# A change to a kernel

A Trainium2 kernel in raw Bass. Each change is traced through the code before it is run; then its result is given, and at the end why.

## The inputs

From the reference program:

~~~python
D_MODEL = 1024
BATCH = 1
SEQ = 512
DEPTH = 1
LRU_WIDTH = 1024
LRU_BLOCKS = 16
LRU_BLOCK_W = LRU_WIDTH // LRU_BLOCKS
CONV_WIDTH = 4
LRU_C = 8.0
HEAD_DIM = 64
N_Q_HEADS = 16
N_KV_HEADS = 4
Q_PER_KV = N_Q_HEADS // N_KV_HEADS
ATTN_WIDTH = N_Q_HEADS * HEAD_DIM
KV_WIDTH = N_KV_HEADS * HEAD_DIM
WINDOW = 128
BLOCK = 128
ROPE_THETA = 10000.0
D_FF = 2816
MACARON_SCALE = 0.5
NORM_EPS = 1e-6
MASK_VALUE = -1e30
IN_WIDTH = 2 * LRU_WIDTH + ATTN_WIDTH + 2 * KV_WIDTH + 2 * D_MODEL
IN_SPLITS = (
    LRU_WIDTH,
    2 * LRU_WIDTH,
    2 * LRU_WIDTH + ATTN_WIDTH,
    2 * LRU_WIDTH + ATTN_WIDTH + KV_WIDTH,
    2 * LRU_WIDTH + ATTN_WIDTH + 2 * KV_WIDTH,
    2 * LRU_WIDTH + ATTN_WIDTH + 2 * KV_WIDTH + D_MODEL,
)
DEPTH_2 = 2
GRID_W = 64
CTX_LEN = 256
N_EVEN = (DEPTH_2 + 1) // 2
N_ODD = DEPTH_2 // 2
EPS = 1e-6
FOURIER_GROUPS = 4
FOURIER_GROUP_DIM = 128
FOURIER_WIDTH = FOURIER_GROUPS * FOURIER_GROUP_DIM
CONV_GROUPS = 4
CONV_WIDTH_2 = 512
CONV_K = 3
def setup_inputs(seed=0):
    out = dict(first_inputs(seed))
    for name, value in second_inputs(seed + 1).items():
        if name != "x":
            out[name + "_2"] = value
    return out
def setup_inputs(seed=0):
    import zlib
    import numpy as np
    out = dict(_drawn_inputs(seed))
    spreads = {}
    factors = {'lru_b_a': 8.0,
     'lru_b_x': 8.0,
     'attn_sinks': 4.373,
     'ffn2_post_g': 2.977,
     'ctx_2': 4.66,
     'b_mod_2': 4.467,
     'norm_mix_g_2': 6.726,
     'norm_ffn_g_2': 35.295,
     'q_norm_g_2': 64.0,
     'k_norm_g_2': 64.0,
     'sink_logit_2': 8.0,
     'b_router_g_2': 64.0,
     'b_router_e_2': 64.0}
    for name, (base, spread) in spreads.items():
        noise = np.random.default_rng([zlib.crc32(name.encode()), seed]).standard_normal(out[name].shape)
        drawn = base * np.exp(spread * noise) if base else spread * noise
        out[name] = __import__('jax').numpy.asarray(drawn.astype(out[name].dtype))
    for name, factor in factors.items():
        out[name] = (out[name] * factor).astype(out[name].dtype)
    return out
~~~

## The kernel

This version passes the check below. Parts that the changes do not touch are left out, as marked.

~~~python
from contextlib import ExitStack
import numpy as np
import concourse.bass as bass
from concourse import mybir
F32 = mybir.dt.float32
F32R = mybir.dt.float32r
I32 = mybir.dt.int32
U32 = mybir.dt.uint32
ACT = mybir.ActivationFunctionType
ALU = mybir.AluOpType
AX = mybir.AxisListType
P = 128
D = 1024
KT = D // P
S = 512
C = 256
# ... lines 17 to 23 left out
NE = 32
NG = 4
EF = 512
MB = 64
NBMAX = -(-2 * SC // MB) + NE
TABW = NBMAX + 1
CONV1 = 4
LRU_C = 8.0
SLOT = FT * P
# ... lines 33 to 45 left out
ROUTE = NG + NE
TT = SC // P
LT = S // P
# ... lines 49 to 52 left out
MOD_TILES = 6 * D // P
MOD_SPLIT, MOD_SWITCH = 2 * MOD_TILES - 15, 3
MOD_OF = {1: [2 * t for t in range(MOD_SPLIT)],
# ... lines 56 to 60 left out
def dense_plan():
    rounds, loads, plan, at = 1, 0, {}, {"w": 0, "d": 0}
    for name, chunks, n in DENSE:
        kind = "d" if name.startswith("down") else "w"
# ... lines 65 to 72 left out
CONSTS = [("ident", 128), ("ones", 128), ("swap1", 128), ("swap2", 128), ("headsum", 128), ("before", 128),
          ("mask1", 256), ("mask2", 384), ("eps", 1), ("half", 1), ("gdesc", NG), ("edesc", NE), ("head", 4 * P), ("tri_lt", NE), ("tri_le", NE), ("count", max(TABW, MB)), ("spread", MB), ("tok", 2 * TT), ("thr", 16)]
# ... lines 75 to 84 left out
def program(nc, d):
    ctx = ExitStack()
    with ctx:
        def sb(name, shape, dt=F32):
            return ctx.enter_context(nc.sbuf_tensor(name, shape, dt))
        def sem(name):
            return ctx.enter_context(nc.semaphore(name))
        plan = dense_plan()
        BIG = 22560
        with ExitStack() as plain:
            def shared(name, n):
                return plain.enter_context(nc.sbuf_tensor(name, [P, n], F32))
            slot = [shared(f"slot{s}", SLOT) for s in range(2)]
            ar_u = shared("ar_u", KT * SC)
            ar_f = shared("ar_f", KT * S)
            cxt_s = shared("cxt", KT * C)
            big = shared("big", BIG)
            tabs = shared("tabs", 4 * S)[:, :].rearrange("p (a t) -> p a t", a=4)
# ... lines 103 to 121 left out
        tmp = sb("tmp", [P, 4, S])
# ... lines 123 to 138 left out
        f = ar_f[:, :].rearrange("p (k t) -> p k t", k=KT)
        hx = u_split[:, KT * S:KT * S + 2 * PIECE]
        hi_ring = [w_high[:, 0, :], w_high[:, 1, :], hx[:, 0:PIECE], hx[:, PIECE:2 * PIECE]]
        mslot = [tabs[:, 2 * h:2 * h + 2, :].rearrange("p a t -> p (a t)") for h in range(2)]
        crow = tmp[:, 2:4, :].rearrange("p a t -> p (a t)")
        rope1, rope2 = (tabs[:, 0, :], tabs[:, 1, :]), (tabs[:, 2, :], tabs[:, 3, :])
# ... lines 145 to 162 left out
        pT1 = [part(work_at + sm_n, [4, 4, P]), tmp[:, :, :].rearrange("p b (i q) -> p b i q", i=4)]
# ... lines 164 to 180 left out
        rec2 = tmp[:, 0, :].rearrange("p (i q) -> p i q", i=4)
# ... lines 182 to 192 left out
        ffn_ring = [w_high[:, h, :] for h in range(2)]
        dft = part(24 * SC + TT * 2 * P, [DFT_AT["c_lat"][0]])
        csd = dft[:, 0:2 * P]
        c_ctx = dft[:, 2 * P:2 * P + 2 * C].rearrange("p (l t) -> p l t", l=2)
        s_ctx = dft[:, 2 * P + 2 * C:2 * P + 4 * C].rearrange("p (l t) -> p l t", l=2)
        c_lat = ar_f[:, 0:4 * S].rearrange("p (l t) -> p l t", l=4)
        s_lat = tmp[:, :, :]
# ... lines 200 to 205 stand in the diff
        hsil = part(m0 + 2 * D, [EF])
        hmul = part(m0 + 2 * D + EF, [EF])
        hT = part(m0 + 3 * D, [EF // P, MB])
        ysb = part(m0 + 3 * D + EF, [EF])
        yrows = [[part((2 * t + x) * D, [D]) for x in range(2)] for t in range(TT)]
        row_bufs = [xg] + [part(m0 + 4 * D + EF + n * D, [D]) for n in range(2)]
        rt = m0 + 7 * D + EF
        lg = part(rt, [TT, ROUTE])
        lgT = part(m0 + D, [SC])
        ge = part(rt + 216, [TT, NG])
        gsel = part(rt + 240, [TT, NG])
        ecand = part(rt + 264, [TT, NE])
        elog = part(rt + 456, [TT, NE])
        oh = [part(rt + 648 + 192 * n, [TT, NE]) for n in range(2)]
        both = part(rt + 1032, [TT, NE])
        rank = part(rt + 1224, [TT, NE])
        over = part(rt + 1416, [TT, NE])
# ... lines 223 to 229 left out
        at_place = part(m0 + 2 * D, [2 * TT, P])
        in_block = part(m0 + 2 * D + 2 * TT * P, [2 * TT, TABW])
# ... lines 232 to 236 left out
        exp_i = sb("exp_i", [1, TABW + 1], I32)
        two_banks = [ctx.enter_context(nc.psum_tensor(f"bank{2 * i}_{2 * i + 1}", [P, 1024], F32)) for i in range(2)]
        bank = [two_banks[i // 2][:, (i % 2) * 512:(i % 2 + 1) * 512] for i in range(4)]
        bank += [ctx.enter_context(nc.psum_tensor(f"bank{i}", [P, 512], F32)) for i in range(4, 8)]
        loaded = sem("loaded")
        small_loaded, dft_loaded = sem("small_loaded"), sem("dft_loaded")
        wload = [sem(f"wload{s}") for s in range(2)]
        full = [sem(f"full{j}") for j in range(4)]
        free = [sem(f"free{j}") for j in range(4)]
        phase_done = sem("phase_done")
        mod_load = [sem(f"mod_load{h}") for h in range(2)]
        mod_done, crow_loaded, crow_ready, tabs_loaded = (sem(n) for n in ("mod_done", "crow_loaded", "crow_ready", "tabs_loaded"))
        an_ready, lat_ready, vh_ready, v_ready = (sem(n) for n in ("an_ready", "lat_ready", "vh_ready", "v_ready"))
        sqk_ready, pair_ready, pair_summed = (sem(n) for n in ("sqk_ready", "pair_ready", "pair_summed"))
        sqd_ready, acc_ready = (sem(n) for n in ("sqd_ready", "acc_ready"))
        silu_ready, scaled_ready = sem("silu_ready"), sem("scaled_ready")
        sq_ready, ssum_ready, std_ready, u_ready = (sem(n) for n in ("sq_ready", "ssum_ready", "std_ready", "u_ready"))
        cond_ready, cxt_loaded, csq_ready = sem("cond_ready"), sem("cxt_loaded"), sem("csq_ready")
        wh_ready, wh_used, wl_ready = sem("wh_ready"), sem("wh_used"), sem("wl_ready")
        mh_ready, mu_ready, mx_ready = (sem(n) for n in ("mh_ready", "mu_ready", "mx_ready"))
        un_ready, ah_ready, act_ready = (sem(n) for n in ("un_ready", "ah_ready", "act_ready"))
        xc_ready, roped = sem("xc_ready"), sem("roped")
        lin_full, lin_free = sem("lin_full"), sem("lin_free")
        gx_ready, decay_ready, msq_ready, mult_ready = (sem(n) for n in ("gx_ready", "decay_ready", "msq_ready", "mult_ready"))
        rcol_full, rcol_ready = sem("rcol_full"), sem("rcol_ready")
        gate_ready = sem("gate_ready")
        rope_full, rope_free = sem("rope_full"), sem("rope_free")
        qsq_ready, qsum_full, qstd_ready, qn_ready = (sem(n) for n in ("qsq_ready", "qsum_full", "qstd_ready", "qn_ready"))
        s_full, s_evac, max_ready = (sem(n) for n in ("s_full", "s_evac", "max_ready"))
        exp_ready, t_full, t_evac = (sem(n) for n in ("exp_ready", "t_full", "t_evac"))
        rec_ready, rec_full, rec_copied, o_full, o_evac = (sem(n) for n in ("rec_ready", "rec_full", "rec_copied", "o_full", "o_evac"))
        ac_full, ac_ready, dft_full, dft_evac = (sem(n) for n in ("ac_full", "ac_ready", "dft_full", "dft_evac"))
        mrg_ready = sem("mrg_ready")
        routing = {n: sem(n) for n in ("lg_full", "lg_copied", "logits", "gexp_in", "gexp", "eexp_in", "eexp", "onehot", "counts", "nblk", "starts", "cmp",
                                       "exp_row", "expert", "ranks", "tab_in", "tab_full", "table",
                                       "xt_tr", "xt_cp", "xt_out", "y_last", "got0", "got1", "sum_ready", "sum_tr", "sum_read")}
        moe = [routing | {n: sem(f"{n}_{l}") for n in
                          ("gathered", "xt_full", "xt_ready", "gate_full",
# ... lines 275 to 280 stand in the diff
        TILES_OF = [TT, LT]
        EARLY_ROWS = 3
        class Phase:
            def __init__(self, eng):
                self.eng, self.n = eng, 0
            def end(self):
                self.n += 1
                self.eng.drain().then_inc(phase_done, 1)
                self.eng.wait_ge(phase_done, 4 * self.n)
        UNITS = 4 * KT
        def unit(second, U):
            n, kv, i = U // 8, U // 4 % 2, U % 4
            lo, hi = max(n - 1, 0), (min(n + 1, LT - 1) if second else n) + 1
            return 4 * kv + i, n, kv, lo, hi, (lo - n + 1) * P, hi - lo + (2 if second else 0)
# ... lines 295 to 317 left out
        def mods_in_down(n):
            left = len(MOD_OF[n]) - sum(MOD_ROUND[n])
            return [left // (KT - 1) + (T < left % (KT - 1)) if T < KT - 1 else 0 for T in range(KT)]
        @block.sync
        def _(sp):
            for dst, src in ((lat[:, :, :], d["x"]), (vecs[:, :], d["vecs"]), (consts[:, :], d["consts"])):
                sp.dma_start(dst, src).then_inc(loaded, 16)
            def stream(name, its):
                r0, l0, c0 = plan[name]
                with sp.Fori(0, its) as i:
                    for s in range(2):
                        sp.wait_ge(full[2 * s + 1], r0 + i)
                        sp.dma_start(slot[s][:, 0:CHUNK],
                                     d["w"][bass.ds(c0 + 2 * i + s, 1)].rearrange("a p n -> (a p) n")).then_inc(wload[s], 16)
            def stream_down(name):
                r0, l0, c0 = plan[name]
                with sp.Fori(0, 2) as i:
                    for t in range(4):
                        s = t % 2
                        if t < 2:
                            sp.wait_ge(full[2 * s + 1], r0 + i)
                        else:
                            sp.wait_ge(full[2 * s], r0 + i + 1)
                        sp.dma_start(slot[s][:, :],
                                     d["wd"][bass.ds(c0 + 4 * i + t, 1)].rearrange("a p n -> (a p) n")).then_inc(wload[s], 16)
            def stream_paired(name, its):
                r0, l0, c0 = plan[name]
                with sp.Fori(0, its) as i:
                    for s in range(2):
                        if s == 0:
                            sp.wait_ge(full[1], r0)
                        sp.wait_ge(full[3], r0 + 2 * i - 1 + s)
                        sp.dma_start(slot[s][:, 0:CHUNK],
                                     d["w"][bass.ds(c0 + 2 * i + s, 1)].rearrange("a p n -> (a p) n")).then_inc(wload[s], 16)
            def stream_experts(l):
                q = moe[l]
                w1 = d["w1"].rearrange("l e (p h k) f -> (l e) h p k f", h=2, p=P)
# ... lines 355 to 388 stand in the diff
            stream("gu2", 11)
            stream_down("down2")
            stream_paired("even_in", 4)
            stream_paired("even_out", 2)
            stream_experts(0)
            stream("q2", 2)
            stream_paired("kv2", 1)
            stream("wo", 2)
            stream_experts(1)
            for t in range(LT):
                sp.wait_ge(moe[1]["sum_read"], TT + t + 1)
                sp.dma_start(d["out"][:, :, t * P:(t + 1) * P], lat[:, :, t * P:(t + 1) * P]).then_inc(stored, 16)
            sp.wait_ge(stored, 16 * LT)
        @block.tensor
        def _(pe):
            phase = Phase(pe)
            norms = [0]
            def dense(name, its, rhs, after=None):
                r0, l0, _ = plan[name]
                with pe.Fori(0, its) as i:
                    for j in range(4):
# ... lines 410 to 413 left out
                        for k in range(KT):
                            w = slot[s][:, (j % 2) * KT * P + k * P:(j % 2) * KT * P + (k + 1) * P]
# ... lines 416 to 420 left out
            def split_products(out, piece, low, high, ready, first, last, free_piece=True, low_ready=None):
# ... lines 422 to 431 left out
                for k in range(n):
                    mm = nc.tensor.matmul(out, piece[1][k], high[k], start=False, stop=(last and k == n - 1))
# ... lines 434 to 440 left out
            def opening(J, r0, w0, piece):
# ... lines 442 to 446 left out
                for k in range(KT):
                    pe.wait_ge(v_ready, KT * J + k + 1)
                    last = k == KT - 1
                    for j in range(3):
# ... lines 451 to 453 left out
                        if last:
                            mm.then_inc(wh_used, 1)
                        if j < 2:
                            mm = nc.tensor.matmul(bank[j][:, :], wl[k], uh[k], start=False, stop=last)
                            if last:
# ... lines 459 to 467 left out
            def gate_up(n, J):
# ... lines 469 to 480 left out
                with pe.Fori(1, GU_ROUNDS) as i:
# ... lines 482 to 491 left out
            def split_dense(name, its, w0, parts, ready, rings=ffn_ring):
                with pe.Fori(0, its) as i:
                    split_round(name, i, w0, parts, ready, rings)
            def down(n):
                r0, _, _ = plan[f"down{n}"]
                w0 = PIECES_BEFORE[n]
                with pe.Fori(0, 2) as i:
                    for t in range(4):
                        j = (0, 2, 1, 3)[t]
                        pe.wait_ge(free[j], r0 + i)
                        for p in range(DOWN_PIECES):
                            q = 4 * GU_ROUNDS + DOWN_PIECES * t + p
                            s, at, ring = ffn_piece(q)
                            w = w0 + q + 1 + i * (4 * DOWN_PIECES)
                            pe.wait_ge(wh_ready, w)
                            ks = range(at.start // P, at.stop // P)
                            pe.wait_ge(act_ready, FT * (n - 1) + ks.stop)
                            piece = tiles_of(hi_ring[ring], len(ks)), tiles_of(w_low[s][:, at], len(ks))
                            mm = split_products(bank[j][:, :], piece, [act_low[:, k, :] for k in ks], [act_high[:, k, :] for k in ks],
                                                None, p == 0, p == DOWN_PIECES - 1, low_ready=lambda: pe.wait_ge(wl_ready, w))
                        mm.then_inc(full[j], 1)
# ... lines 513 to 517 left out
            def paired(name, its, low, high, ready):
                r0, _, _ = plan[name]
                w0 = PIECES_BEFORE[name]
                with pe.Fori(0, its) as i:
# ... lines 522 to 547 left out
            def ffn(n, J):
                gate_up(n, J)
                down(n)
                output_sum(2 * n - 1)
            def att_scores(second, U):
                x, n, kv, lo, hi, _, per = unit(second, U)
# ... lines 554 to 556 left out
                for s in range(2):
                    h = slice(64 * s, 64 * s + 64)
                    mm = nc.tensor.matmul(bank[2 + s][:, 0:(hi - lo) * P], q[h, x, n * P:(n + 1) * P], k[h, kv, lo * P:hi * P],
# ... lines 560 to 592 left out
            def att_values(second, G):
                U = 4 * G + 3
                x, n, kv, lo, hi, _, per = unit(second, U)
# ... lines 596 to 600 left out
                for y in range(per):
                    tile = lo + y if y < hi - lo else LT + y - (hi - lo)
# ... lines 603 to 606 left out
            def moe_layer(l):
# ... lines 608 to 628 left out
                for j in range(nt):
                    mm = nc.tensor.matmul(bank[4][0:NE, 0:2], both[:, j, :], ones[:, 0:2], start=(j == 0), stop=(j == nt - 1))
                mm.then_inc(q["counts"], 1)
                pe.wait_ge(q["nblk"], l + 1)
                nc.tensor.matmul(bank[5][:, 0:NE], nbb[0:NE, :], const("tri_lt")[0:NE, :], start=True, stop=True)
                nc.tensor.matmul(bank[6][0:NE, 0:2], const("tri_le")[0:NE, :], nbb[0:NE, 0:2], start=True, stop=True)
                nc.tensor.matmul(bank[7][0:2, TABW:TABW + 2], nbb[0:NE, 0:2], ones[0:NE, 0:2], start=True, stop=True).then_inc(q["starts"], 1)
                pe.wait_ge(q["cmp"], l + 1)
                nc.tensor.matmul(bank[6][0:2, 64:64 + TABW], ones[0:NE, 0:2], cmpb[0:NE, 0:TABW], start=True, stop=True).then_inc(q["exp_row"], 1)
                for t in range(nt):
                    for j in range(t + 1):
                        mm = nc.tensor.matmul(bank[3][:, t * NE:(t + 1) * NE], ones if j < t else const("before"), both[:, j, :],
# ... lines 641 to 647 left out
                            mm = nc.tensor.matmul(bank[2][:, 0:TABW], at_place[:, x, :], in_block[:, x, :],
                                                  start=(x == 0), stop=(x == 2 * nt - 1))
                        mm.then_inc(q["tab_full"], 1)
                lo, hi = slice(0, MB), slice(MB, 2 * MB)
                def spread_x(b):
                    pe.wait_ge(q["gathered"], 16 * (b + 1))
                    nc.tensor.matmul(bank[2][:, 0:MB], xg[lo, 0:D:KT], ident[lo, lo], start=True, stop=True)
# ... lines 655 to 684 stand in the diff
                    pe.wait_ge(q["h_ready"], b + 1)
                    nc.tensor.matmul(bank[6][:, 0:MB], hmul[hi, 0:EF:EF // P], ident[hi, hi], start=True, stop=True)
                    for k in range(1, EF // P):
                        tr = nc.tensor.transpose(bank[6][:, k * MB:(k + 1) * MB], hmul[hi, k:EF:EF // P], ident[hi, hi])
                    tr.then_inc(q["htp_full"], 1)
                phase.end()
                last = pe.value_load(exp_i[0:1, TABW:TABW + 1], min_val=2, max_val=NBMAX - 1)
                spread_x(0)
                up(0, first=True)
# ... lines 694 to 703 stand in the diff
                    spread_h(b)
                out(last)
                phase.end()
                for t in range(nt):
                    pe.wait_ge(q["sum_ready"], TT * l + t + 1)
                    if t > 1:
                        pe.wait_ge(q["sum_read"], TT * l + t - 1)
# ... lines 711 to 746 left out
            def mixer_tile(t, lo, hi, ready=None):
# ... lines 748 to 751 left out
                for n in range(2 * KT):
# ... lines 753 to 757 left out
                    mm = nc.tensor.matmul(out, wh[n // 2], (lo, hi)[n % 2][n // 2], start=(n == 0), stop=False)
                mm.then_inc(wh_used, 1)
                pe.wait_ge(wl_ready, W_MIX + t + 1)
                for k in range(KT):
# ... lines 762 to 764 left out
                    mm = nc.tensor.matmul(out, wl[k], hi[k], start=False, stop=(k == KT - 1))
# ... lines 766 to 874 left out
            for x in range(len(HEAD_TILES) + ROPE_LAG):
# ... lines 876 to 878 left out
                if x < len(HEAD_TILES):
# ... lines 880 to 883 left out
                    nc.tensor.matmul(bank[4][:, 0:n], const("headsum"), tmp[:, x % 2, 0:n], start=True, stop=True).then_inc(qsum_full, 1)
# ... lines 885 to 907 left out
        def _(act):
            phase = Phase(act)
            norms = [0]
            def squares(src, u, a=0, last=True, after=None):
                for k in range(KT):
                    if after is not None:
                        act.wait_ge(lat_ready, after + k + 1)
                    i = nc.scalar.activation(u[:, k, a:a + src.shape[2]], src[:, k, :], ACT.Square)
                    if last:
# ... lines 917 to 935 left out
            def std(context=False):
                norms[0] += 1
                act.wait_ge(ssum_ready, norms[0])
                i = nc.scalar.activation(rs[:, 0:S], bank[4][:, :], ACT.Sqrt, bias=const("eps"), scale=1.0 / D)
                if context:
                    i = nc.scalar.activation(rs[:, S:SC], bank[5][:, 0:C], ACT.Sqrt, bias=const("eps"), scale=1.0 / D)
# ... lines 942 to 948 left out
            def high(s, at, ring, load, used, rings=ffn_ring, lows=False):
                if load is not None:
                    act.wait_ge(wload[s], load)
# ... lines 952 to 955 left out
                nc.scalar.activation(rings[ring][:, 0:at.stop - at.start], slot[s][:, at], ACT.Copy).then_inc(wh_ready, 1)
# ... lines 957 to 960 left out
            def paired_highs(name, its, evac=None):
                r0, l0, _ = plan[name]
                w0 = PIECES_BEFORE[name]
                def chunk(i, s, last=False):
                    for j in range(4):
                        h = j // 2
                        if j % 2 == 0 and not last:
# ... lines 968 to 970 left out
                with act.Fori(0, its - 1) as i:
# ... lines 972 to 974 left out
                chunk(its - 1, 1, last=True)
            def ffn_high(n, q, used=None):
# ... lines 977 to 979 left out
                else:
                    l0, at_load = plan[f"down{n}"][1], (q - 4 * GU_ROUNDS) // DOWN_PIECES // 2
                used = used or PIECES_BEFORE[n] + (q - 3 if q > 3 else 0)
                high(s, at, ring, 16 * (l0 + 1 + at_load), used if used > 0 else None, hi_ring, lows=True)
            def ffn(n, J, g, first, post):
# ... lines 985 to 991 left out
                for i in range(GU_ROUNDS):
# ... lines 993 to 995 left out
                    for j in range(2):
                        act.wait_ge(free[j], r0 + 1 + i)
                        nc.scalar.activation(tmp[:, j, :], tmp[:, j, :], ACT.Silu).then_inc(silu_ready, 1)
                    ffn_high(n, 4 * i + 4)
                    ffn_high(n, 4 * i + 5)
                    for j in range(2):
                        act.wait_ge(scaled_ready, FT * (n - 1) + 2 * i + j + 1)
                        nc.scalar.activation(act_high[:, 2 * i + j, :], tmp[:, j, :], ACT.Copy).then_inc(ah_ready, 1)
                    if n == 2 and i == MOD_SWITCH - 1:
                        act.wait_ge(mod_done, 2 * MOD_TILES)
# ... lines 1006 to 1014 left out
                r0 = plan[f"down{n}"][0]
# ... lines 1016 to 1053 left out
            def moe_layer(l):
# ... lines 1055 to 1064 left out
                def rows(t):
# ... lines 1066 to 1070 left out
                    nc.scalar.activation(row[:, 512:D], bank[1][:, :], ACT.Copy).then_inc(q["xt_cp"], 1)
# ... lines 1072 to 1079 left out
                def silu(b, first=False):
                    act.wait_ge(q["gate_full"], b + 1)
# ... lines 1082 to 1084 left out
                def copy_y(b, first=False):
                    act.wait_ge(q["w2_done"], b + 1)
# ... lines 1087 to 1090 left out
                last = act.value_load(exp_i[0:1, TABW:TABW + 1], min_val=2, max_val=NBMAX - 1)
# ... lines 1092 to 1094 left out
                with act.Fori(2, last + 1) as b:
                    copy_y(b - 1)
                    silu(b)
                copy_y(last)
# ... lines 1099 to 1119 left out
            act.wait_ge(mod_done, len(MOD_OF[1]))
            act.dma_start(tabs[:, 0:2, :], d["rope"][:, 0:2, :]).then_inc(tabs_loaded, 16)
# ... lines 1122 to 1143 left out
            def decays(first, last):
                for t in range(first, last):
                    nc.scalar.activation(xbr[:, t, 0:S], gr[:, t, :], ACT.Exp, scale=lam8[:, 1, t:t + 1])
                act.drain()
                for t in range(first, last):
# ... lines 1149 to 1151 left out
                    nc.scalar.activation(tmp[:, t % 4, :], xbr[:, t, 0:S], ACT.Square).then_inc(decay_ready, 1)
# ... lines 1153 to 1176 left out
            def merged_split(t):
                act.wait_ge(mrg_ready, t + 1)
                nc.scalar.activation(m_high[:, t, :], tmp[:, t % 4, :], ACT.Copy, scale=0.5).then_inc(mh_ready, 1)
# ... lines 1180 to 1233 left out
                    mixer_high(OUT1 + T + 2)
                if T == KT - 1:
                    ffn_high(2, 0, used=PIECES_BEFORE[2] - 1)
                    ffn_high(2, 1)
                output(T, T % 4, r0 + 1 + T // 4, vec("mix_post_g"))
            std()
# ... lines 1240 to 1247 stand in the diff
            squares(cxt[:, :, :], u2, S, last=False)
            act.drain().then_inc(csq_ready, 1)
            for dst, name in ((csd, "cs_d"), (c_ctx, "c_ctx"), (s_ctx, "s_ctx"), (c_lat, "c_lat"), (s_lat, "s_lat")):
                a, n = DFT_AT[name]
                src = d["dft"][:, a:a + n]
                if len(dst.shape) == 3:
                    src = src.rearrange("p (l t) -> p l t", l=dst.shape[1])
                act.dma_start(dst, src).then_inc(dft_loaded, 16)
# ... lines 1256 to 1276 left out
            phase.end()
            paired_first("even_out")
            for k in range(KT):
                nc.scalar.activation(y_high[:, k, :], yt[:, k, :], ACT.Copy).then_inc(mh_ready, 1)
            paired_highs("even_out", 2)
            phase.end()
            squares(cxt[:, :, :], u2, S, last=False)
# ... lines 1284 to 1289 stand in the diff
            std(context=True)
            for k in range(KT):
                act.wait_ge(un_ready, KT + k + 1)
                nc.scalar.activation(u2[:, k, 0:S], u2[:, k, 0:S], ACT.Identity, bias=mod[:, 1, 0, k, 0:1])
                act.drain()
                nc.scalar.activation(h_high[:, k, :], u2[:, k, :], ACT.Copy).then_inc(mh_ready, 1)
            r0, l0, _ = plan["q2"]
            w0 = PIECES_BEFORE["qkv"]
            with act.Fori(0, 2) as i:
# ... lines 1299 to 1306 left out
            def head_squares(x):
# ... lines 1308 to 1311 left out
                nc.scalar.activation(tmp[:, x % 2, 0:HEAD_TILES[x].shape[1]], HEAD_TILES[x], ACT.Square).then_inc(qsq_ready, 1)
            head_squares(0)
            for x in range(len(HEAD_TILES)):
                if x in (1, 3):
                    high(1, halves[x // 2], x // 2, 16 * (l0 + 1), w0 + KT + x // 2 + 1, even_ring)
                if x < 8:
                    j = x % 4
                    act.wait_ge(full[j], r0 + 1 + x // 4)
                    if x < 4:
                        a, n = ((0, S), (S, C))[j % 2]
                        dst = kt2[:, j // 2, a:a + n]
                    else:
                        a, t = ((0, 2), (2, 2), (4, 1), (5, 1))[j]
                        dst, n = v2[:, a:a + t, :], t * C
                    nc.scalar.activation(dst, bank[j][:, 0:n], ACT.Copy).then_inc(free[j], 1)
# ... lines 1327 to 1332 left out
                nc.scalar.activation(tmp[:, 2 + x % 2, 0:n], bank[4][:, 0:n], ACT.Sqrt, bias=const("eps"),
# ... lines 1334 to 1352 left out
        def _(dve):
# ... lines 1354 to 1362 left out
            def low(n, q):
                s, at, ring = ffn_piece(q)
                dve.wait_ge(wh_ready, PIECES_BEFORE[n] + q + 1)
                nc.vector.tensor_tensor(w_low[s][:, at], slot[s][:, at], hi_ring[ring][:, 0:at.stop - at.start].bitcast(F32),
# ... lines 1367 to 1389 left out
            def mod_norm(l, which, context, shift=0):
                rsqrt(SC if context else S)
                for k in range(KT):
                    parts = [(0, lat, 0, S)] + ([(1, cxt, S, C)] if context else [])
                    for st, src, a, n in parts:
                        i = nc.vector.scalar_tensor_tensor(u2[:, k, a:a + n], src[:, k, :], amod[:, l, which, st, k:k + 1],
                                                       rs[:, a:a + n], ALU.mult, ALU.mult)
                    if shift:
                        dve.drain()
                        for st, src, a, n in parts[2 - shift:]:
# ... lines 1400 to 1402 left out
            def mod_tile(m):
                idx = (MOD_OF[1] + MOD_OF[2])[m]
                dve.wait_ge(mod_load[m % 2], 16 * (m // 2 + 1))
                nc.vector.scalar_tensor_tensor(mslot[m % 2], mslot[m % 2], 1.0, crow, ALU.mult, ALU.mult,
                                               accum_out=modf[:, idx:idx + 1]).then_inc(mod_done, 1)
# ... lines 1408 to 1414 left out
            def mixer_low(p):
                s, at = piece_at(p)
                dve.wait_ge(wh_ready, W_MIX + p + 1)
                nc.vector.tensor_tensor(w_low[s][:, at], slot[s][:, at], hi_ring[ring_of(p)].bitcast(F32),
# ... lines 1419 to 1441 left out
            def ffn(n, J, g):
                taken = [0 if n == 1 else len(MOD_OF[1])]
# ... lines 1444 to 1456 left out
                for i in range(GU_ROUNDS):
# ... lines 1458 to 1460 left out
                    def gate(j):
# ... lines 1462 to 1464 left out
                        nc.vector.tensor_tensor(tmp[:, j, :], bank[j][:, :], rs[:, 0:S], ALU.mult).then_inc(free[j], 1)
                    def up(j):
                        dve.wait_ge(full[2 + j], r0 + 1 + i)
                        dve.wait_ge(silu_ready, done + j + 1)
                        nc.vector.tensor_tensor(tmp[:, j, :], tmp[:, j, :], bank[2 + j][:, :], ALU.mult).then_inc(free[2 + j], 1)
                        dve.drain()
                        nc.vector.tensor_tensor(tmp[:, j, :], tmp[:, j, :], rs[:, 0:S], ALU.mult).then_inc(scaled_ready, 1)
# ... lines 1472 to 1478 left out
                    up(0)
                    low(n, 4 * i + 4)
                    low(n, 4 * i + 5)
                    up(1)
                    for j in range(2):
                        dve.wait_ge(ah_ready, done + j + 1)
                        nc.vector.tensor_tensor(act_low[:, 2 * i + j, :], tmp[:, j, :], act_high[:, 2 * i + j, :].bitcast(F32),
# ... lines 1486 to 1488 left out
                for T, count in enumerate(mods_in_down(n)):
                    if T > 1:
                        output_squares(plan[f"down{n}"][0], T - 1, (0, 2, 1, 3)[(T - 1) % 4])
# ... lines 1492 to 1500 left out
            def att_stats(second, U):
                x, n, kv, lo, hi, m0, per = unit(second, U)
                w = (hi - lo) * P
# ... lines 1504 to 1526 left out
            def rope(src, cos, sin, count0):
                for x, a in enumerate(src):
# ... lines 1529 to 1534 left out
            def moe_layer(l):
# ... lines 1536 to 1538 left out
                def over_last(dst, src, op):
                    nc.vector.tensor_reduce(dst, src, AX.X, op)
                    dve.drain()
                def first_max(dst, cand, src, best, desc, n):
                    nc.vector.tensor_tensor(cand, src, bc(best, n), ALU.is_equal)
# ... lines 1544 to 1547 left out
                    nc.vector.tensor_tensor(dst, cand, bc(scal[:, 11, 0:nt], n), ALU.is_equal)
# ... lines 1549 to 1574 left out
                first_max(oh[0][:, 0:nt, :], ecv, elv, sc(2), const("edesc"), NE)
# ... lines 1576 to 1578 left out
                first_max(oh[1][:, 0:nt, :], ecv, elv, sc(3), const("edesc"), NE)
# ... lines 1580 to 1592 left out
                nc.vector.tensor_scalar(col[0:NE, 0:1], bank[4][0:NE, 0:1], 1.0, None, ALU.mult)
                dve.drain()
                nthr = -(-2 * SC // 2 // MB)
                nc.vector.tensor_scalar(cmpb[0:NE, 0:nthr], const("thr")[0:NE, 0:nthr], col[0:NE, 0:1], None, ALU.is_lt)
                dve.drain()
                nc.vector.tensor_reduce(col[0:NE, 1:2], cmpb[0:NE, 0:nthr], AX.X, ALU.add)
                dve.drain()
                nc.vector.tensor_scalar(nbb[0:NE, :], ones[0:NE, :], col[0:NE, 1:2], None, ALU.mult)
                dve.drain().then_inc(q["nblk"], 1)
                dve.wait_ge(q["starts"], l + 1)
                nc.vector.tensor_copy(col[0:NE, 2:3], bank[6][0:NE, 0:1])
                dve.drain()
                nc.vector.tensor_scalar(cmpb[0:NE, 0:TABW], const("count")[0:NE, 0:TABW], col[0:NE, 2:3], None, ALU.is_ge)
                dve.drain().then_inc(q["cmp"], 1)
                dve.wait_ge(q["exp_row"], l + 1)
                nc.vector.tensor_scalar(exp_i[0:1, 0:TABW], bank[6][0:1, 64:64 + TABW], float(NE - 1), None, ALU.min)
                nc.vector.tensor_scalar(exp_i[0:1, TABW:TABW + 1], bank[7][0:1, TABW:TABW + 1], -1.0, None, ALU.add)
# ... lines 1610 to 1654 left out
                def copy_x(b):
                    dve.wait_ge(q["xt_full"], b + 1)
                    nc.vector.tensor_copy(xT, bank[2][:, :]).then_inc(q["xt_ready"], 1)
                def mul(b, first=False):
                    dve.wait_ge(q["up_full"], b + 1)
# ... lines 1660 to 1663 left out
                def copy_h(b):
                    dve.wait_ge(q["htp_full"], b + 1)
                    nc.vector.tensor_copy(hT, bank[6][:, 0:EF // P * MB]).then_inc(q["ht_ready"], 1)
                phase.end()
                last = dve.value_load(exp_i[0:1, TABW:TABW + 1], min_val=2, max_val=NBMAX - 1)
# ... lines 1669 to 1680 left out
                for t in range(nt + 1):
# ... lines 1682 to 1687 left out
                    if t > 0:
                        n = t - 1
                        dve.wait_ge(q["sum_tr"], TT * l + n + 1)
                        st, dst = (0, lat[:, :, n * P:(n + 1) * P]) if n < LT else (1, cxt[:, :, (n - LT) * P:(n - LT + 1) * P])
# ... lines 1692 to 1716 left out
            def scaled(t, dst):
                dve.wait_ge(full[t % 4], done(t))
                nc.vector.tensor_tensor(dst, bank[t % 2 if t >= GA else t % 4][:, :], rs[:, 0:S], ALU.mult).then_inc(free[t % 4], 1)
# ... lines 1720 to 1730 left out
            def powers(t):
                dve.wait_ge(decay_ready, t + 1)
                nc.vector.scalar_tensor_tensor(gr[:, t, :], tmp[:, t % 4, :], 1.0, gr[:, t, :], ALU.add, ALU.mult).then_inc(msq_ready, 1)
# ... lines 1734 to 1741 left out
            def rotate(x):
                a = qk1[:, x, :]
                dve.wait_ge(rope_full, x + 1)
                nc.vector.tensor_tensor(rope_at, bank[6][:, :], tabs[:, 1, :], ALU.mult).then_inc(rope_free, 1)
# ... lines 1746 to 1766 left out
            def by_gate(t, gate, dst):
                dve.wait_ge(full[t % 4], done(t))
                nc.vector.scalar_tensor_tensor(dst, gate, 1.0, bank[t % 2][:, :], ALU.add, ALU.mult).then_inc(free[t % 4], 1)
# ... lines 1770 to 1777 left out
            for p in range(1, OUT1 + 1):
# ... lines 1779 to 1802 left out
                if p == QT + 1:
                    dve.wait_ge(tabs_loaded, 16)
# ... lines 1805 to 1858 left out
            w2 = vec("conv_w2")
# ... lines 1860 to 1897 left out
            dve.wait_ge(tabs_loaded, 32)
# ... lines 1899 to 1925 left out
        def _(pool):
            phase = Phase(pool)
            def moe_layer(l):
# ... lines 1929 to 1949 left out
                last = pool.value_load(exp_i[0:1, TABW:TABW + 1], min_val=2, max_val=NBMAX - 1)
# ... lines 1951 to 1963 left out
            def paired_lows(name, its, src, lo, hi, count, step=1):
# ... lines 1965 to 1968 left out
                for k in range(0, KT, step):
                    pool.wait_ge(mh_ready, count + k + 1)
                    nc.gpsimd.tensor_tensor(lo[:, k, :], src[:, k, :], hi[:, k, :].bitcast(F32), ALU.subtract).then_inc(mu_ready, 1)
# ... lines 1972 to 1978 left out
            def mod_loads(n):
                first = 0 if n == 1 else len(MOD_OF[1])
                for m in range(first, first + len(MOD_OF[n])):
                    if m > 1:
                        pool.wait_ge(mod_done, m - 1)
                    pool.dma_start(mslot[m % 2], d["wm"][(MOD_OF[1] + MOD_OF[2])[m] // 2]).then_inc(mod_load[m % 2], 16)
# ... lines 1985 to 2062 left out
def kernel(**inputs):
# ... lines 2064 to 2076 left out
    def down(n):
        return x[f"ffn{n}_w_down"][0].reshape(FT, P, KT, P).transpose(2, 1, 0, 3).reshape(KT, P, SLOT)
# ... lines 2079 to 2111 left out
~~~

## The check

Each version is built for the chip and then run in the instruction-level simulator with its race detector on. The run must end, and the outputs must be finite and agree with the reference within bounds. A version can fail by a data race, a semaphore race, a deadlock, NaN or inf, wrong values, a read of memory that it has not written, or a refusal by the build. The simulator fills memory that was never written with NaN and refuses most reads of bytes that still belong to an earlier tile.

## Change 1, to the kernel above

~~~diff
--- before.py
+++ after.py
@@ -200,6 +200,8 @@
         assert att2 <= FT * S and KT * SC <= ring_at[0]
         h_high, h_low = flat[1][:, 0:KT * SC].rearrange("p (k t) -> p k t", k=KT), u2_low
         wslot = [part(2048 * c, [2048]) for c in range(6)]
+        wside = [v[:, 0:2048] for v in slot] + [ar_f[:, c * 2048:(c + 1) * 2048] for c in range(2)] + \
+            [v[:, :, :].rearrange("p a t -> p (a t)") for v in (tabs, tmp)]
         m0 = 6 * 2048
         xg = part(m0, [D])
         xT = part(m0 + D, [KT, MB])
@@ -275,6 +277,7 @@
                            "up_full", "sg_ready", "h_ready", "htp_full", "ht_ready", "y_ready", "y_written",
                            "w2_done")} for l in range(2)]
         mload = [[sem(f"mload{c}_{l}") for c in range(6)] for l in range(2)]
+        sload = [sem(f"sload{c}") for c in range(6)]
         mdone = [[sem(f"mdone{c}_{l}") for c in range(2)] for l in range(2)]
         stored = sem("stored")
         block = ctx.enter_context(nc.Block())
@@ -355,34 +358,42 @@
                 w3 = d["w3"].rearrange("l e (p h k) f -> (l e) h p k f", h=2, p=P)
                 w2 = d["w2"].rearrange("l e (p h k) f -> (l e) h p k f", h=2, p=P)
                 ORDER = (0, 2, 1, 3, 4, 5)
-                def load(c, e, wanted=None):
-                    dst = wslot[c].rearrange("p (k f) -> p k f", k=4 if c < 4 else 2)
+                def load(c, e, wanted=None, side=False):
+                    dst = (wside if side else wslot)[c].rearrange("p (k f) -> p k f", k=4 if c < 4 else 2)
                     src = (w1, w3, w2)[c // 2][bass.ds(e + l * NE, 1), c % 2].rearrange("e p k f -> (e p) k f")
-                    sp.dma_start(dst, src, cond=wanted).then_inc(mload[l][c], 16)
-                def up(b):
+                    sp.dma_start(dst, src, cond=wanted).then_inc(sload[c] if side else mload[l][c], 16)
+                def up(b, read=None):
                     e = sp.value_load(exp_i[0:1, bass.ds(b, 1)], min_val=0, max_val=NE - 1)
                     for c in ORDER[:4]:
-                        sp.wait_ge([mdone[l][0], q["gate_full"], mdone[l][1], q["up_full"]][c], b)
+                        sp.wait_ge([mdone[l][0], q["gate_full"], mdone[l][1], q["up_full"]][c], read or b)
                         load(c, e)
-                def down(b):
+                def down(b, read=None):
                     e = sp.value_load(exp_i[0:1, bass.ds(b, 1)], min_val=0, max_val=NE - 1)
-                    sp.wait_ge(q["w2_done"], b)
+                    sp.wait_ge(q["w2_done"], read or b)
                     for c in ORDER[4:]:
                         load(c, e)
                 sp.wait_ge(phase_done, 4 * (3, 8)[l])
                 for c in ORDER:
                     load(c, 0)
+                sp.wait_ge(phase_done, 4 * (3, 9)[l])
+                for c in ORDER:
+                    load(c, 1, side=True)
                 sp.wait_ge(q["expert"], l + 1)
                 last = sp.value_load(exp_i[0:1, TABW:TABW + 1], min_val=2, max_val=NBMAX - 1)
                 e0 = sp.value_load(exp_i[0:1, 0:1], min_val=0, max_val=NE - 1)
                 for c in ORDER:
                     sp.wait_ge(mload[l][c], 16)
                     load(c, e0, wanted=e0 > 0)
-                up(1)
-                down(1)
-                with sp.Fori(2, last + 1) as b:
+                e1 = sp.value_load(exp_i[0:1, 1:2], min_val=0, max_val=NE - 1)
+                for c in ORDER:
+                    sp.wait_ge(sload[c], 32 * l + 16)
+                    load(c, e1, wanted=e1 != 1, side=True)
+                up(2, read=1)
+                down(2, read=1)
+                with sp.Fori(3, last + 1) as b:
                     up(b)
                     down(b)
+                sp.wait_ge(q["w2_done"], 2)
             stream("gu1", 11)
             stream_down("down1")
             stream("mixer", MIXER_PIECES // 4)
@@ -655,30 +666,35 @@
                     for k in range(1, KT):
                         tr = nc.tensor.transpose(bank[2][:, k * MB:(k + 1) * MB], xg[lo, k:D:KT], ident[lo, lo])
                     tr.then_inc(q["xt_full"], 1)
-                def up(b, first=False):
+                def weights(b, c, first, side):
+                    if side:
+                        pe.wait_ge(sload[c], 32 * (l + 1))
+                    else:
+                        pe.wait_ge(mload[l][c], 32 if first else 16 * (b + 1))
+                    return (wside if side else wslot)[c]
+                def up(b, first=False, side=False):
                     pe.wait_ge(q["xt_ready"], b + 1)
                     if not first:
                         pe.wait_ge(q["h_ready"], b)
                     for c in range(2):
-                        pe.wait_ge(mload[l][c], 16 * (b + 2))
-                        pe.wait_ge(mload[l][2 + c], 16 * (b + 2))
+                        w1, w3 = weights(b, c, first, side), weights(b, 2 + c, first, side)
                         for k in range(4):
                             flags = dict(start=(c == 0 and k == 0), stop=(c == 1 and k == 3))
-                            ga = nc.tensor.matmul(bank[0][lo, :], xT[:, 4 * c + k, :], wslot[c][:, k * EF:(k + 1) * EF], **flags)
+                            ga = nc.tensor.matmul(bank[0][lo, :], xT[:, 4 * c + k, :], w1[:, k * EF:(k + 1) * EF], **flags)
                             if k == 3:
                                 ga.then_inc([mdone[l][0], q["gate_full"]][c], 1)
-                            mm = nc.tensor.matmul(bank[0][hi, :], xT[:, 4 * c + k, :], wslot[2 + c][:, k * EF:(k + 1) * EF], **flags)
+                            mm = nc.tensor.matmul(bank[0][hi, :], xT[:, 4 * c + k, :], w3[:, k * EF:(k + 1) * EF], **flags)
                         mm.then_inc([mdone[l][1], q["up_full"]][c], 1)
-                def out(b, first=False):
+                def out(b, first=False, side=False):
                     pe.wait_ge(q["ht_ready"], b + 1)
                     if not first:
                         pe.wait_ge(q["y_ready"], b)
                     for c in range(2):
-                        pe.wait_ge(mload[l][4 + c], 16 * (b + 2))
+                        w2 = weights(b, 4 + c, first, side)
                         for k in range(2):
                             for n, half in enumerate((lo, hi)):
                                 mm = nc.tensor.matmul(bank[4][half, :], hT[:, 2 * c + k, :],
-                                                      wslot[4 + c][:, k * D + n * 512:k * D + (n + 1) * 512],
+                                                      w2[:, k * D + n * 512:k * D + (n + 1) * 512],
                                                       start=(c == 0 and k == 0), stop=(c == 1 and k == 1))
                     mm.then_inc(q["w2_done"], 1)
                 def spread_h(b):
@@ -694,10 +710,14 @@
                 spread_x(1)
                 spread_h(0)
                 out(0, first=True)
-                up(1)
+                up(1, side=True)
                 spread_x(2)
                 spread_h(1)
-                with pe.Fori(2, last + 1) as b:
+                out(1, side=True)
+                up(2)
+                spread_x(3)
+                spread_h(2)
+                with pe.Fori(3, last + 1) as b:
                     out(b - 1)
                     up(b)
                     spread_x(b + 1)
@@ -1240,8 +1260,6 @@
             ffn(2, 2, "ffn2_pre_g", 2, lambda: None)
             act.wait_ge(wh_used, PIECES_BEFORE["even_in"])
             act.dma_start(cxt, d["ctx"]).then_inc(cxt_loaded, 16)
-            act.wait_ge(mod_done, len(MOD_OF[1]) + len(MOD_OF[2]))
-            act.dma_start(tabs[:, 2:4, :], d["rope"][:, 2:4, :]).then_inc(tabs_loaded, 16)
             paired_first("even_in")
             squares(lat[:, :, :], u2, after=2 * KT)
             act.wait_ge(cxt_loaded, 16)
@@ -1284,6 +1302,7 @@
             squares(lat[:, :, :], u2)
             std(context=True)
             moe_layer(0)
+            act.dma_start(tabs[:, 2:4, :], d["rope"][:, 2:4, :]).then_inc(tabs_loaded, 16)
             paired_first("qkv", "q2")
             squares(cxt[:, :, :], u2, S, last=False)
             squares(lat[:, :, :], u2)
~~~

### Trace

1. The diff, in order.
- `wside`: six [P, 2048] F32 views on slot[0], slot[1], the two 2048-column halves of ar_f, tabs and tmp.
- `sload`: six new semaphores, shared by both layers.
- SP `stream_experts`: expert 1 goes ahead into `wside`, with a conditional reload for block 1. `up`/`down` take `read`, block 2 is peeled, the loop starts at 3, and a final `w2_done` wait is added.
- PE: `weights` picks the ring and the wait. Block 1 reads the side ring, block 2 is peeled, and the loop starts at 3.
- ACT: a `mod_done` wait and the load of tabs[:, 2:4] leave the place after ffn2; the load returns after `moe_layer(0)`.

2. Shapes. D_FF 2816 gives FT 22 and SLOT 2816, so `v[:, 0:2048]` fits. ar_f has 8*512 = 4096 columns, exactly two halves. tabs and tmp are 4*512 = 2048 each. `load` views these as (k f): four rows of 512 for c < 4 and two of 1024 for c 4 and 5. PE slices `k * EF` and `k * D + n * 512` end at 2048 in both cases. No SBUF is added. The views are F32 SBUF, legal for DMA and as a moving operand. The definition of `part`, hence the dtype of `wslot`, is left out; `csd` from `part` and `s_lat` from tmp are loaded in one loop, which is consistent with F32.

3. Counts on `mload`. The prefetch gives 16, and the conditional reload for block 0 gives 32. SP then calls `up(2, read=1)` and `down(2, read=1)`, giving 48; b = 3 gives 64; b = 15 gives 256. PE waits 32 for block 0, then `16 * (b + 1)`: 48 at b = 2, 64 at 3, 256 at 15. These agree at every trip. The old `16 * (b + 2)` would have been one too high now that block 1 leaves this ring.

4. Can SP overwrite `wslot` while it is read? `up(2, read=1)` waits for `mdone`, `gate_full` and `up_full` at 1, so block 0 has read its four chunks. `down(2, read=1)` waits `w2_done` at 1, block 0 again; block 1 reads elsewhere. At b = 3 the waits ask for 3, so blocks 0, 1 and 2 have incremented. At b = 15 they ask for 15, blocks 0 to 14. The increments sit on the matmuls themselves, which the Trainium skill's PSUM page calls a completion signal. Each overwrite is closed by its own wait.

5. Counts on `sload`. Layer 0: prefetch 16, SP waits `32 * l + 16` = 16, reload 32, PE waits 32. Layer 1 starts at 32: prefetch 48, SP waits 48, reload 64, PE waits 64. One DMA per semaphore is in flight at a time, so no partial sums mix; the DMA page warns about two in flight on one semaphore, and the wait for 16 or 48 keeps them apart. A skipped conditional DMA must still increment; block 0's 16 to 32 step under `wanted=e0 > 0` has that same requirement. The new condition `e1 != 1` is a comparison of a loaded value. If it evaluated as always true, the reload would only repeat the correct expert.

6. Does block 1 receive the right expert? The prefetch takes 1, with source row `1 + l * NE`. `e1` is read from exp_i[0:1, 1:2] after `q["expert"]`, and a different value reloads all six chunks. The values are right either way.

7. PE order. Formerly: out(0), up(1), spread_x(2), spread_h(1), then at b = 2 out(1), up(2), spread_x(3), spread_h(2). The peeled lines emit exactly that, then b = 3 onward. ACT still loops from 2 with `copy_y(b - 1)`, `silu(b)`, so the hand-offs are unchanged. The loop's range can be empty only at last = 2. Layer 0 has 1536 assignments in blocks of 64, at least 24 blocks; layer 1 has 1024, at least 16. The loops run.

8. Are the side buffers free when prefetched? Layer 0 waits four engines times phase 3. ACT closes a phase after even_out, before the squares and `moe_layer(0)`. The dft reads of ar_f and tmp, the paired reads of slot and the mod tiles in tabs precede drained phase ends. SP issued the even_out loads earlier, and their consumers waited for them. Layer 1 waits phase 9, one past the older prefetch gate. SP has already issued `stream("wo", 2)` there, so the question is whether wo has finished with slot. The numbered phase calls are partly left out. Three phases inside `moe_layer(0)` follow 3, and 8 is an existing prefetch gate ahead of routing, so 9 is the wo end or at latest the end of routing. Neither depends on a side load, so no cycle appears.

9. Does routing write tmp, tabs, ar_f or slot during block 1? Printed MoE scratch (`xg`, `xT`, `hsil`, `hmul`, `hT`, `lg`, `oh`) is at m0 or above; `squares` before the layer writes u2, and `std` writes rs. Some lines of `moe_layer` are left out; the printed ones show no conflict.

10. After the layer. `stream("q2")` writes slot only after `sp.wait_ge(q["w2_done"], 2)`, which follows out(1) and therefore every side read. ACT and DVE reuse tmp after the phase end that PE reaches after `out(last)`.

11. The moved rope load. It could have clobbered side chunk 4 at its old place, or been clobbered. Now it follows `moe_layer(0)`, whose phase end follows PE's reads of tabs. The removed `mod_done` wait protected mslot in tabs; DVE has passed phase ends since its mod tiles. ACT's later `mod` bias comes behind `un_ready`. DVE's `tabs_loaded` wait at 32 must come after its `moe_layer(0)`; the surrounding lines are left out, and it is printed between the conv and the end of DVE, where the rope2 use belongs. If it stood earlier, DVE would hang, but no printed line says so.

12. Forecast: a pass. The riskiest new access is the side load into live shared buffers, closed before by phases 3 and 9, and after by `w2_done` at 2. Residual risk is an unseen tmp or ar_f use in the MoE layer, or an earlier tabs wait.

Verdict before the run: it passes the check (chance of passing: 80 in 100).

### Result

The version passed the check. It also gave the right result on a Trainium2 chip.

## Why change 1 passed

A near version failed with a data race:

~~~text
RaceCondition: Single-core race (core 0)
WRITE(slot0) without proper synchronization with prior op READ(slot0) which is PE instruction #8788, but this WRITE is only synchronized with PE instructions through #8787. The current op is SDMA packets on HWDGE queue of SP (qSPDynamicHW) engines 0,1,2,3,4,5,6,7,8,9,10,11,12,13,14,15 (#323 on engine 0).
Prior Instruction I-6638 :  PE Matmult wait:S[free0]>=R[PE_tmp_6635] out=[dt.float32@bank0_1_set:[[1024, 128], [1, 512]]] in=[dt.float32@ar_f_set:[[4096, 128], [1, 512]], dt.float32@slot0_set:[[2816, 128], [1, 128]]] start_tensor_calc=True stop_tensor_calc=False tile_size=(128, 128) tile_position=(0, 0) 
[cut]
~~~

From that version to this one:

~~~diff
--- before.py
+++ after.py
@@ -376,4 +376,5 @@
                 for c in ORDER:
                     load(c, 0)
+                sp.wait_ge(phase_done, 4 * (3, 9)[l])
                 for c in ORDER:
                     load(c, 1, side=True)
~~~

The riskiest point is the early load of expert 1 into `wside`, whose first two views lie on `slot`. SP reaches it while earlier dense work may still read those slots. The line that holds it is `sp.wait_ge(phase_done, 4 * (3, 9)[l])`: each of four engines drains before incrementing `phase_done`, so the load waits for phase 9 in layer 1.

The near version differs by that line alone. In layer 0 it repeats the phase 3 gate already made by `(3, 8)[l]`, so only layer 1 changes. Without it the side load followed phase 8, and the message shows a WRITE of slot0 from SP's queue against PE #8788, a matmul reading slot0 and ar_f into bank 0, ordered only through #8787. That matmul is likely in `wo`, whose weights `stream("wo", 2)` loads just before `stream_experts(1)`; the message does not name it. The older phase 8 gate was enough for `wslot`, which is other memory.

At the far end later streams stay off the slots until block 1's last read: the loop's `down(b)` already waits for `w2_done` at 3 or more, and `sp.wait_ge(q["w2_done"], 2)` would be needed only if the loop were empty.

The rule comes from the message and the code: a DMA into a reused buffer must wait for its last reader when that reader is another engine's instruction, as the PE matmul is here. No run shows the near version on a chip.

The trace in hindsight. The forecast was right. Step 8 decided it: it asked whether `wo` had finished with slot and closed that with phase 9, the wait the near version lacks. Recounts hold: `mload` 32, 48, 64 and 256; `sload` 16, 32, 48 and 64; at least 24 and 16 blocks.

Step 8's place for phase 9 and its claim about dft and mod reads rested on left-out lines, as did step 9 on MoE scratch and step 11 on the `tabs_loaded` wait. For layer 1 the trace asked only about slot, leaving ar_f, tabs and tmp untested against earlier work. The pass settles these doubts for the runs made, including the chip's right result.

To carry over. When a prefetch gains a second ring on buffers shared with earlier work, check per layer that its gate lies past the last reader of those buffers; a gate that suffices for the private ring may be one phase too early.
